# A change to a kernel

A Trainium2 kernel in Tile. Each change is traced through the code before it is run; then its result is given, and at the end why.

## The inputs

From the reference program:

~~~python
D_MODEL = 1024
BATCH = 1
SEQ = 128
DEPTH = 1
DEC_BATCH = 1
DEC_SEQ = 1024
PAST_LEN = 128
GRID_W = 64
N_ATT_HEADS = 8
DIFF_HEAD_DIM = 64
V_HEAD_DIM = 2 * DIFF_HEAD_DIM
QK_WIDTH = N_ATT_HEADS * 2 * DIFF_HEAD_DIM
D_ATT = N_ATT_HEADS * V_HEAD_DIM
D_LRU = 1024
N_LRU_BLOCKS = 8
LRU_BLOCK = D_LRU // N_LRU_BLOCKS
CONV_WIDTH = 4
LRU_C = 8.0
D_MIX = D_ATT + D_LRU
SPLITS = (QK_WIDTH, 2 * QK_WIDTH, 2 * QK_WIDTH + D_ATT, 2 * QK_WIDTH + 2 * D_ATT, 2 * QK_WIDTH + 2 * D_ATT + D_LRU)
D_IN_TOTAL = 2 * QK_WIDTH + 2 * D_ATT + 2 * D_LRU
ROPE_BASE = 10000.0
Q_BLOCK = 128
EPS = 1e-6
kernel_name = "hybrid_diffattn_rglru_prefix_step"
_drawn_inputs = setup_inputs
def setup_inputs(seed: int = 0) -> dict:
    key = jax.random.key(seed)
    ks = jax.random.split(key, 32)
    f32 = jnp.float32
    nrm = lambda k, s, sc: jax.random.normal(k, s, f32) * sc
    a0 = jax.random.uniform(ks[20], (DEPTH, 2, D_LRU), f32, 0.9, 0.999)
    s0 = a0 ** (1.0 / LRU_C)
    return {
        "x_prompt": nrm(ks[0], (BATCH, SEQ, D_MODEL), 1.0),
        "x_sample": nrm(ks[1], (DEC_BATCH, DEC_SEQ, D_MODEL), 1.0),
        "cache_k": nrm(ks[2], (DEC_BATCH, DEPTH, PAST_LEN, N_ATT_HEADS, 2 * DIFF_HEAD_DIM), 1.0),
        "cache_v": nrm(ks[3], (DEC_BATCH, DEPTH, PAST_LEN, N_ATT_HEADS, V_HEAD_DIM), 1.0),
        "state_lru": nrm(ks[4], (DEC_BATCH, DEPTH, 2, D_LRU), 0.5),
        "c": nrm(ks[5], (DEC_BATCH, D_MODEL), 1.0),
        "c_ctx": nrm(ks[6], (D_MODEL,), 1.0),
        "w_ada": nrm(ks[7], (DEPTH, D_MODEL, 3 * D_MODEL), 0.5 * D_MODEL ** -0.5),
        "b_ada": nrm(ks[8], (DEPTH, 3 * D_MODEL), 0.02),
        "g_pre": 1.0 + nrm(ks[9], (DEPTH, D_MODEL), 0.02),
        "w_in": nrm(ks[10], (DEPTH, D_MODEL, D_IN_TOTAL), D_MODEL ** -0.5),
        "lambda_q1": nrm(ks[11], (DEPTH, DIFF_HEAD_DIM), 0.1),
        "lambda_k1": nrm(ks[12], (DEPTH, DIFF_HEAD_DIM), 0.1),
        "lambda_q2": nrm(ks[13], (DEPTH, DIFF_HEAD_DIM), 0.1),
        "lambda_k2": nrm(ks[14], (DEPTH, DIFF_HEAD_DIM), 0.1),
        "g_subln": 1.0 + nrm(ks[15], (DEPTH, V_HEAD_DIM), 0.02),
        "conv_w": nrm(ks[16], (DEPTH, CONV_WIDTH, D_LRU), CONV_WIDTH ** -0.5),
        "conv_b": nrm(ks[17], (DEPTH, D_LRU), 0.02),
        "w_rgate": nrm(ks[18], (DEPTH, 2, N_LRU_BLOCKS, LRU_BLOCK, LRU_BLOCK), LRU_BLOCK ** -0.5),
        "b_rgate": nrm(ks[19], (DEPTH, 2, D_LRU), 0.02),
        "w_igate": nrm(ks[21], (DEPTH, 2, N_LRU_BLOCKS, LRU_BLOCK, LRU_BLOCK), LRU_BLOCK ** -0.5),
        "b_igate": nrm(ks[22], (DEPTH, 2, D_LRU), 0.02),
        "lru_lambda": jnp.log(s0) - jnp.log1p(-s0),
        "w_out": nrm(ks[23], (DEPTH, D_MIX, D_MODEL), D_MIX ** -0.5),
        "g_post": 1.0 + nrm(ks[24], (DEPTH, D_MODEL), 0.02),
    }
def setup_inputs(seed=0):
    import zlib
    import numpy as np
    out = dict(_drawn_inputs(seed))
    spreads = {}
    factors = {'cache_k': 8.0,
     'cache_v': 8.0,
     'state_lru': 3.653,
     'g_pre': 2.991,
     'lambda_q1': 3.533,
     'lambda_k1': 8.0,
     'lambda_q2': 8.0,
     'lambda_k2': 8.0,
     'g_subln': 26.343,
     'b_rgate': 8.0,
     'b_igate': 7.495,
     'g_post': 22.65}
    for name, (base, spread) in spreads.items():
        noise = np.random.default_rng([zlib.crc32(name.encode()), seed]).standard_normal(out[name].shape)
        drawn = base * np.exp(spread * noise) if base else spread * noise
        out[name] = __import__('jax').numpy.asarray(drawn.astype(out[name].dtype))
    for name, factor in factors.items():
        out[name] = (out[name] * factor).astype(out[name].dtype)
    return out
~~~

## The kernel

This version passes the check below. Parts that the changes do not touch are left out, as marked.

~~~python
from contextlib import ExitStack
import numpy as np
import concourse.bass as bass
import concourse.tile as tile
from concourse import mybir
from concourse._compat import with_exitstack
from concourse.masks import make_identity
F32 = mybir.dt.float32
F32R = mybir.dt.float32r
F16 = mybir.dt.float16
I32 = mybir.dt.int32
AF = mybir.ActivationFunctionType
ALU = mybir.AluOpType
AX = mybir.AxisListType
PSUM = bass.MemoryType.PSUM
DRAM = bass.MemoryType.DRAM
P = 128
D = 1024
KT = D // P
NH = 8
HD = 64
CTX = 128
LAT = 1024
T = CTX + LAT
CH = 384
NCH = T // CH
KEYS = CTX + LAT
NT = T // P
UW = 1158
UC = UW // 3
ULAT = 130
EPS = 1e-6
SC = 32.0
# ... lines 34 to 40 stand in the diff
    for count, a, b in SPANS:
        done, phase = 0, 0
        for n in range(a, b + 1):
            left = count - done
            want = count * (n + 1 - a) / (b + 1 - a) - done
            first = 1 if phase == 3 else 0
            if phase == 0:
                second = 3
            elif phase == 3:
                second = 3 if want > 3.0 else 2
            else:
                second = 4 - phase
            second = left - first if n == b else min(second, left - first)
            out[n] = (first, second)
            done += first + second
            phase = (phase + first + second) % 4
        assert done == count, (count, done)
    return out
GRANULES = _granules()
LAG = 4
VSC = 2.0 ** 14
VEC_LAYOUT = [
    ("b_ada", 24), ("g_pre", 8), ("conv_w", 32), ("conv_b", 8), ("b_rgate", 16),
    ("b_igate", 16), ("lru_lambda", 16), ("state_lru", 16), ("g_subln", 1), ("cond", 16),
]
VEC_OFF = {}
_o = 0
for _n, _w in VEC_LAYOUT:
    VEC_OFF[_n] = (_o, _o + _w)
    _o += _w
NVEC = _o
@with_exitstack
def hybrid_step_kernel(ctx: ExitStack, tc: tile.TileContext, io):
    nc = tc.nc
    V, S, G, PE = nc.vector, nc.scalar, nc.gpsimd, nc.tensor
    const = ctx.enter_context(tc.tile_pool(name="const", bufs=1))
    dr = ctx.enter_context(tc.tile_pool(name="dr", bufs=1, space=DRAM))
    def f(ap):
        return ap.bitcast(F32)
    def move(out, in_):
        nc.sync.dma_start(out=f(out), in_=f(in_))
    def split_lo(eng, lo, val, hi):
        eng.tensor_tensor(out=lo, in0=val, in1=f(hi), op=ALU.subtract)
# ... lines 84 to 87 left out
    qs = [dr.tile([P, 3, T], F32R, name=f"qs{h}") for h in range(NH)]
    ks = dr.tile([P, 2, NH, T + CTX], F32R, name="ks")
    vs = [dr.tile([P, 2, 2, 10, P], F16, name=f"vs{i}") for i in range(NH // 2)]
    sgs = [dr.tile([P, T], F32, name=f"sgs{h}") for h in range(NH)]
    mixg = [dr.tile([P, len(g), 2, T], F32R, name=f"mix{i}") for i, g in enumerate(GROUPS)]
    mix = {kt: mixg[i][:, j] for i, g in enumerate(GROUPS) for j, kt in enumerate(g)}
# ... lines 94 to 103 left out
    G.memset(onesf, 1.0)
    G.memset(epsc, EPS)
    make_identity(nc, ident)
    epsh = const.tile([P, NH], F32, name="epsh")
# ... lines 108 to 121 left out
            V.tensor_scalar(out=yi, in0=x.bitcast(I32), scalar1=1, scalar2=None, op0=ALU.logical_shift_right)
        elif k == 2:
            V.tensor_scalar(out=yi, in0=yi, scalar1=-1, scalar2=0x5F3759DF, op0=ALU.mult, op1=ALU.add)
        elif k == 3:
            V.tensor_scalar(out=x, in0=x, scalar1=-0.5, scalar2=None, op0=ALU.mult)
        elif k % 3 == 1:
            V.tensor_tensor(out=t, in0=y, in1=y, op=ALU.mult)
        elif k % 3 == 2:
            V.tensor_tensor(out=t, in0=t, in1=x, op=ALU.mult)
        else:
            V.scalar_tensor_tensor(out=y, in0=t, scalar=1.5, in1=y, op0=ALU.add, op1=ALU.mult)
    NEWTON = range(1, 13)
    tiles = [(h, i) for h in range(NH - 1) for i in range(NT)] + [(NH - 1, i) for i in (3, 4, 5, 6, 7, 8, 1, 2, 0)]
    NTL = len(tiles)
    kts, vts, qts, ots, kqs, st = {}, {}, {}, {}, {}, {}
    wo_raws = {}
    def load_wo(kt, half):
        wo_raws[kt, half] = kp.tile([P, 512], F32, tag="wor", name=f"wor{kt}_{half}", bufs=4)
        nc.sync.dma_start(out=wo_raws[kt, half], in_=io["w_out"][kt * P:(kt + 1) * P, half * 512:(half + 1) * 512])
    wos = {}
    def split_wo(kt, half, eng=G):
        wh = kp.tile([P, 512], F32R, tag="woh", name=f"woh{kt}_{half}", bufs=8)
        wl = kp.tile([P, 512], F32R, tag="wol", name=f"wol{kt}_{half}", bufs=8)
        S.copy(out=wh, in_=wo_raws[kt, half])
        split_lo(eng, wl, wo_raws[kt, half], wh)
        wos[kt, half] = (wh, wl)
    def load_k(h, mp):
        if mp == 0:
            kts[h] = kp.tile([P, 2, T + CTX], F32R, tag="kt", name=f"kt{h}")
        move(out=kts[h][:, mp], in_=ks[:, mp, h])
    def load_v(h):
        vts[h] = kp.tile([P, 2, 10, P], F16, tag="vt", name=f"vt{h}")
# ... lines 154 to 160 stand in the diff
        def big(name):
            return psa.tile([P, 3, 512], F32, tag="big", name=name)
        def small(name):
            return psa.tile([P, 512], F32, tag="small", name=name, bufs=5)
        hp = pa.enter_context(tc.tile_pool(name="hp", bufs=1))
        hTh = [hp.tile([P, T], F32R, name=f"hTh{k}") for k in range(KT)]
        hTl = [hp.tile([P, T], F32R, name=f"hTl{k}") for k in range(KT)]
        wp = pa.enter_context(tc.tile_pool(name="wp", bufs=2))
        order = []
        for pr in range(4):
            for m in range(2):
                order += [(16 + pr, m), (20 + pr, m)]
        for pr in range(4):
            order += [(b + pr, m) for b in (0, 4, 8) for m in range(2)]
        for pr in range(4):
            order += [(12 + pr, m) for m in range(2)]
        raws, wts = {}, {}
        cnt = {"load": 0, "split": 0, "tick": 0}
        def w_load():
            i = cnt["load"]
            if i < len(order):
                pair, m = order[i]
                raws[i] = wp.tile([P, KT, P], F32, tag="wraw", name=f"wraw{i}", bufs=3)
                nc.sync.dma_start(out=raws[i], in_=io["w_in"][2 * pair + m])
                cnt["load"] += 1
        def w_split():
            i = cnt["split"]
            if i < len(order):
                pair, m = order[i]
                if m == 0:
                    wts[pair] = tuple(wp.tile([P, 2, KT, P], F32R, tag=t, name=f"{t}{pair}") for t in ("whi", "wlo"))
                hi, lo = wts[pair]
                S.copy(out=hi[:, m], in_=raws[i])
                split_lo(G, lo[:, m], raws[i], hi[:, m])
# ... lines 195 to 197 left out
        def after(d, fn):
            later.setdefault(cnt["tick"] + d, []).append(fn)
        def tick():
            cnt["tick"] += 1
            for fn in later.pop(cnt["tick"], []):
                fn()
        def chunk(acc, pair, m, j, k0=0, k1=KT):
            hi, lo = wts[pair]
            c = slice(j * CH, (j + 1) * CH)
            for k in range(k0, k1):
                mm3(acc[:, :CH], hi[:, m, k], lo[:, m, k], hTh[k][:, c], hTl[k][:, c], k == 0, k == KT - 1)
        with ExitStack() as stp:
            sp = stp.enter_context(tc.tile_pool(name="sp", bufs=1))
            sw = stp.enter_context(tc.tile_pool(name="sw", bufs=2))
# ... lines 212 to 221 left out
            xt = [sp.tile([P, T], F32, name=f"xt{k}") for k in range(KT)]
# ... lines 223 to 245 left out
            qsum = sp.tile([P, T], F32, name="qsum")
            xc = sp.tile([P, NT], F32, name="xc0")
            yc = sp.tile([P, NT], F32, name="yc0")
            tcol = sp.tile([P, NT], F32, name="tc0")
# ... lines 250 to 271 left out
            def normed(k):
                V.tensor_tensor(out=xt[k].rearrange("p (j c) -> p j c", j=3), in0=xt[k].rearrange("p (j c) -> p j c", j=3),
                                in1=rb[:, :, :CH], op=ALU.mult)
            def modulate(k, eng=V):
                for w, a, b in ((1, 0, CTX), (0, CTX, T)):
                    if eng is V:
                        V.tensor_scalar(out=xt[k][:, a:b], in0=xt[k][:, a:b], scalar1=sc1[:, w, k:k + 1],
                                        scalar2=sh1[:, w, k:k + 1], op0=ALU.mult, op1=ALU.add)
                    else:
                        S.activation(out=xt[k][:, a:b], in_=xt[k][:, a:b], func=AF.Identity, scale=sc1[:, w, k:k + 1],
                                     bias=sh1[:, w, k:k + 1])
                S.copy(out=hTh[k], in_=xt[k])
            def h_lo(k):
                split_lo(V if k in (0, 3, 4, 6, 7) else G, hTl[k], xt[k], hTh[k])
            def sqsum(k):
                sq = qsum if k == 0 else sw.tile([P, T], F32, tag="sq", name=f"sq{k}", bufs=2)
                S.activation(out=sq, in_=xt[k], func=AF.Square)
                if k:
                    V.tensor_tensor(out=qsum, in0=qsum, in1=sq, op=ALU.add)
# ... lines 291 to 297 left out
            for t in range(NT):
                PE.matmul(ssq[:, t:t + 1], lhsT=qsum[:, t * P:(t + 1) * P], rhs=onesf[:, 0:1], start=True, stop=True)
            V.tensor_scalar(out=xc, in0=ssq[:, :NT], scalar1=1.0 / D, scalar2=EPS, op0=ALU.mult, op1=ALU.add)
            for k in NEWTON:
# ... lines 302 to 305 left out
            for t in range(NT):
# ... lines 307 to 388 left out
        for t_ in xp:
            G.memset(t_[:, 0:1], 0.0)
            G.memset(t_[:, 129:131], 0.0)
            G.memset(t_[:, 1155:UW + 3], 0.0)
        def x_evac(n, j, acc):
            x_ = xp[n % 2]
            if j == 0:
                S.copy(out=x_[:, 1:1 + CTX], in_=acc[:, :CTX])
                S.copy(out=x_[:, 131:131 + CH - CTX], in_=acc[:, CTX:CH])
            else:
                S.copy(out=x_[:, 131 + j * CH - CTX:131 + (j + 1) * CH - CTX], in_=acc[:, :CH])
# ... lines 400 to 423 left out
        def split_u(n):
            b = blk[n]
            b["ul"] = lp.tile([P, UW], F32R, tag="ul", name=f"ul{n}", bufs=1)
            split_lo(G, b["ul"], b["u"], b["uh"])
        def gate(n, d, kind):
            b = blk[n]
            gwh, gwl = b["gw"]
            ga = big(f"ga{n}_{d}_{kind}")
            for j in range(3):
                c = slice(j * UC, (j + 1) * UC)
                mm3(ga[:, j, :UC], gwh[:, kind + d], gwl[:, kind + d], b["uh"][:, c], b["ul"][:, c], True, True)
            b0 = VEC_OFF["b_igate" if kind else "b_rgate"][0] + 8 * d + n
            gs = lp.tile([P, UW], F32, tag=f"gs{kind}", name=f"gs{n}_{d}_{kind}")
            S.activation(out=gs.rearrange("p (j c) -> p j c", j=3), in_=ga[:, :, :UC], func=AF.Sigmoid,
                         bias=vec[:, b0:b0 + 1])
            b[d, kind] = gs
        def decays(n):
            b = blk[n]
            for d in range(2):
                sidx = 8 * d + n
                b["a", d] = lp.tile([P, UW], F32, tag="a", name=f"a{n}_{d}")
                S.activation(out=b["a", d], in_=b[d, 0], func=AF.Exp, scale=spn[:, sidx:sidx + 1])
                S.activation(out=b[d, 0], in_=b[d, 0], func=AF.Tanh, scale=spp[:, sidx:sidx + 1])
        def weights(n):
            b = blk[n]
            for d in range(2):
                w_ = b["w", d] = lp.tile([P, UW], F32, tag="w", name=f"w{n}_{d}")
                V.tensor_tensor(out=w_, in0=b["a", d], in1=b["a", d], op=ALU.mult)
                V.scalar_tensor_tensor(out=w_, in0=w_, scalar=1.0, in1=b[d, 0], op0=ALU.add, op1=ALU.mult)
        def gated(n, d):
            b = blk[n]
            G.tensor_tensor(out=b[d, 2], in0=b[d, 2], in1=b["u"], op=ALU.mult)
# ... lines 456 to 470 left out
        def silu(pool, tag, name, accs):
            sg = pool.tile([P, T], F32, tag=tag, name=name)
            for j in range(NCH):
                S.activation(out=sg[:, j * CH:(j + 1) * CH], in_=accs[j][:, :CH], func=AF.Sigmoid)
            return sg
        def silu_mult(sg, accs):
            for j in range(NCH):
                c = slice(j * CH, (j + 1) * CH)
                V.tensor_tensor(out=sg[:, c], in0=accs[j][:, :CH], in1=sg[:, c], op=ALU.mult)
        def both(n):
            hf, hb = blk[n]["w", 0], blk[n]["w", 1]
            for a, b in ((0, CTX), (ULAT, ULAT + LAT)):
                G.tensor_tensor(out=hf[:, a:b], in0=hf[:, a:b], in1=hb[:, a:b], op=ALU.add)
        def mixed(n):
            sg, hf = blk[n]["sg"], blk[n]["w", 0]
            for a, b, o in ((0, CTX, 0), (CTX, T, ULAT - CTX)):
                V.tensor_tensor(out=sg[:, a:b], in0=sg[:, a:b], in1=hf[:, a + o:b + o], op=ALU.mult)
        def mix_split(n):
            sg = blk[n]["sg"]
            mh = lp.tile([P, T], F32R, tag="a", name=f"lmh{n}")
            ml = lp.tile([P, T], F32R, tag="a", name=f"lml{n}")
            V.tensor_copy(out=mh, in_=sg)
            split_lo(G, ml, sg, mh)
            blk[n]["mix"] = (mh, ml)
        def mix_send(n):
            for i, m in enumerate(blk.pop(n)["mix"]):
                move(out=mix[KT + n][:, i], in_=m)
        def qk_evac(t_, which, j, acc):
            S.activation(out=t_[:, j * CH:(j + 1) * CH], in_=acc[:, :CH], func=AF.Copy, scale=1.0 if which else HD ** -0.5)
        def next_chunk(n, j):
            if n + 1 < NH:
                acc = small(f"x{n + 1}_{j}")
                chunk(acc, 16 + (n + 1) // 2, (n + 1) % 2, j)
                x_evac(n + 1, j, acc)
            else:
                if j == 0:
                    blk["q0"] = lp.tile([P, T], F32, tag="u", name="qfq0")
                qk_chunk(0, 0, blk["q0"], j)
        def qk_chunk(which, h, t_, j):
            acc = small(f"{'qk'[which]}{h}_{j}")
# ... lines 511 to 515 left out
        for n in range(NH):
# ... lines 517 to 530 left out
            for j in range(NCH):
                acc = small(f"g{n}_{j}")
                chunk(acc, 20 + n // 2, n % 2, j)
                gaccs.append(acc)
                if j == 0 and n + 1 < NH:
# ... lines 536 to 544 left out
            gate(n, 0, 0)
# ... lines 546 to 550 left out
            gate(n, 1, 0)
# ... lines 552 to 555 left out
            gate(n, 0, 2)
# ... lines 557 to 559 left out
            gate(n, 1, 2)
        def finish_state():
            nc.sync.dma_start(out=io["o_state"], in_=stout)
        p = NH - 1
# ... lines 564 to 575 left out
        def split_store(t_, w_, name, tags=("a", "w")):
            hi = lp.tile([P, T], F32R, tag=tags[0], name=f"hi{name}")
            lo = lp.tile([P, T], F32R, tag=tags[1], name=f"lo{name}")
            S.copy(out=hi[:, :w_], in_=t_)
            split_lo(G, lo[:, :w_], t_, hi[:, :w_])
            return hi[:, :w_], lo[:, :w_]
        def cached_keys():
            ck = lp.tile([P, NH * P], F32, tag="xp", name="ck")
            nc.sync.dma_start(out=ck, in_=io["cache_kT"].rearrange("p h c -> p (h c)"))
            cks = split_store(ck, NH * P, "ck")
            def send():
                for mp in range(2):
                    for part in range(2):
                        r = 64 * (mp ^ part)
                        move(out=ks[r:r + 64, mp, :, T:],
                             in_=cks[part][64 * mp:64 * mp + 64].rearrange("p (h c) -> p h c", h=NH))
# ... lines 592 to 600 left out
        def qk_block(which, h):
# ... lines 602 to 607 left out
            else:
                t_ = lp.tile([P, T], F32, tag="u", name=f"qf{name}")
# ... lines 610 to 623 left out
            def halves(tags=("a", "w")):
                d["hl"] = split_store(t_, T, name, tags)
            def send():
                hi, lo = d["hl"]
                if which == 0:
                    for m2 in range(2):
                        for r in (slice(0, 64), slice(64, 128)):
                            move(out=qs[h][r, m2], in_=hi[64 * m2:64 * m2 + 64])
                    move(out=qs[h][:, 2], in_=lo)
                else:
                    for mp in range(2):
                        for part, val in enumerate((hi, lo)):
                            r = 64 * (mp ^ part)
                            move(out=ks[r:r + 64, mp, h, 0:T], in_=val[64 * mp:64 * mp + 64])
# ... lines 638 to 640 left out
        def v_block(pr):
            vf = [lp.tile([P, 10, P], F32, tag="gs0", name=f"vf{pr}_{m}") for m in range(2)]
# ... lines 643 to 649 left out
            for t in range(NT):
                acc = small(f"v{pr}_{t}")
                a3 = acc[:, :2 * P].rearrange("p (m c) -> p m c", m=2)
                c = slice(t * P, (t + 1) * P)
# ... lines 654 to 685 left out
            def halves():
                d["v16"] = []
                for m in range(2):
                    v16 = lp.tile([P, 2, 10, P], F16, tag="gs2", name=f"v16_{pr}_{m}")
                    S.activation(out=v16[:, 0], in_=vf[m], func=AF.Copy, scale=sgv[:, m:m + 1])
# ... lines 691 to 702 left out
        def gate_step(i):
            half, k = divmod(i, KT)
            c = slice(half * 512, (half + 1) * 512)
# ... lines 706 to 721 left out
                    b_ = lp.tile([2, 2, 512], F32, tag="gw", name=f"gb{half}", bufs=1)
                    nc.sync.dma_start(out=b_[:, 0], in_=io["b_gate"][:, c].to_broadcast([2, 512]))
                    nc.sync.dma_start(out=b_[:, 1], in_=io["g_post"][:, c].to_broadcast([2, 512]))
                    V.tensor_tensor(out=b_[:, 0], in0=acc[0:2], in1=b_[:, 0], op=ALU.add)
                    V.tensor_tensor(out=b_[:, 0], in0=b_[:, 0], in1=b_[:, 1], op=ALU.mult)
                    nc.sync.dma_start(out=gate_d[:, c], in_=b_[:, 0])
            after(2, split)
            after(4, mult)
        for i in range(2 * KT):
            after(20 + 4 * i, (lambda i=i: gate_step(i)))
        for pr in range(NH // 2):
            for which in range(2):
                for m in range(2):
                    qk_block(which, 2 * pr + m)
            v_block(pr)
        def g_block(pool, h):
            gaccs = []
            for j in range(NCH):
                acc = small(f"ga{h}_{j}")
                chunk(acc, 12 + h // 2, h % 2, j)
                gaccs.append(acc)
                if j == 0:
                    w_split()
                tick()
            sg = silu(pool, "sg", f"sg{h}", gaccs)
            silu_mult(sg, gaccs)
            after(1, lambda: (nc.scalar if h == NH - 1 else nc.sync).dma_start(out=sgs[h], in_=sg))
        g_block(lp, 0)
        for _ in range(3):
            tick()
        lp_.close()
        kp = ctx.enter_context(tc.tile_pool(name="kp", bufs=2, side="right", reuse_waits="tile"))
# ... lines 754 to 760 stand in the diff
            load_wo(kt, 0)
        for h in range(1, NH):
            g_block(gp_, h)
            if h in (2, 4):
                for kt in GROUPS[0]:
                    split_wo(kt, h // 4)
                    if h == 2:
                        load_wo(kt, 1)
        tick()
    with ExitStack() as pb:
        psb = pb.enter_context(tc.tile_pool(name="psb", bufs=2, space=PSUM))
        kb = pb.enter_context(tc.tile_pool(name="kb", bufs=1, reuse_waits="tile"))
        op = pb.enter_context(tc.tile_pool(name="op", bufs=1, reuse_waits="tile"))
        acc_o = [op.tile([P, D], F32, name=f"acc{t}") for t in range(NT)]
        def big(name):
            return psb.tile([P, 3, 512], F32, tag="big", name=name)
        def small(name, tag):
            return psb.tile([P, 512], F32, tag=tag, name=name, bufs=1)
        lts = {}
        def load_lt(g, t):
            lts[g, t] = op.tile([P, 4, 2, P], F32R, tag="lt", name=f"lt{g}_{t}", bufs=4)
            move(out=lts[g, t].rearrange("p k s c -> p (k s) c"),
                 in_=mixg[g][:, :, :, t * P:(t + 1) * P].rearrange("p k s c -> p (k s) c"))
        def load_lt_pair(ts):
            tile_ = op.tile([P, 2, 4, P], F32R, tag="lt", name=f"lt3_{ts[0]}", bufs=4)
            for a, t in enumerate(ts):
                move(out=tile_[:, a], in_=mixg[3][:, :, :, t * P:(t + 1) * P].rearrange("p k s c -> p (k s) c"))
                lts[3, t] = tile_[:, a].rearrange("p (k s) c -> p k s c", k=2)
        def out_mm(po, g, t, half, i):
            lt, kts_ = lts[g, t], GROUPS[g]
            wh, wl = wos[kts_[i], half]
# ... lines 792 to 795 left out
        def out_mms_last(po, t, half):
            tc_ = slice(t * P, (t + 1) * P)
            for kt in (6, 7):
                m = last[kt]
                wh, wl = wos[kt, half]
                mm3(po, m[:, 0, tc_], m[:, 1, tc_], wh, wl, False, kt == 7)
# ... lines 802 to 807 left out
        last = {}
        def geom(i):
            return (0, CTX) if i == 0 else (CTX, KEYS)
        def scores(n, mp, between=None):
            h, i = tiles[n]
            key0, nk = geom(i)
            if mp == 0:
                st[n] = {"mx": kb.tile([P, 2], F32, tag="mx", name=f"mx{n}", bufs=4),
                         "sm": kb.tile([P, 1], F32, tag="sm", name=f"sm{n}", bufs=4)}
                if n % NT == 0:
                    kqs[h] = kb.tile([P, NT], F32, tag="kq", name=f"kq{h}", bufs=3)
            d = st[n]
            total = d["sm"] if mp else kqs[h][:, i:i + 1]
            w_ = min(CH, nk)
            sps = big(f"s{n}_{mp}")
            rows = slice(64 * mp, 64 * mp + 64)
            qt, kt_ = qts[h, i], kts[h]
            for j in range(nk // w_):
                c = slice(key0 + j * w_, key0 + (j + 1) * w_)
                PE.matmul(sps[:, j, :w_], lhsT=qt[:, mp], rhs=kt_[:, mp, c], start=True, stop=False)
                PE.matmul(sps[:, j, :w_], lhsT=qt[rows, 2], rhs=kt_[rows, mp, c], start=False, stop=True)
# ... lines 829 to 834 left out
            e_ = kb.tile([P, KEYS], F32, tag=f"e{mp}", name=f"e{n}_{mp}", bufs=2)
# ... lines 836 to 838 left out
        def recip(n):
            d = st[n]
            h, i = tiles[n]
            d["fa"] = kb.tile([P, 1], F32, tag="fa", name=f"fa{n}", bufs=4)
            V.reciprocal(out=d["fa"], in_=d["sm"])
            V.scalar_tensor_tensor(out=d["fa"], in0=d["fa"], scalar=lam, in1=kqs[h][:, i:i + 1], op0=ALU.mult,
                                   op1=ALU.mult)
        def combine(n):
            d = st[n]
            h, i = tiles[n]
            nk = geom(i)[1]
            e0, e1 = d["e", 0], d["e", 1]
            V.scalar_tensor_tensor(out=e1, in0=e1, scalar=d["fa"], in1=e0, op0=ALU.mult, op1=ALU.subtract)
            a16 = kb.tile([P, 2 * KEYS], F16, tag="a16", name=f"a16_{n}", bufs=2)
            S.copy(out=a16[:, 0:nk], in_=e1)
            G.tensor_tensor(out=a16[:, nk:2 * nk], in0=e1, in1=a16[:, 0:nk], op=ALU.subtract)
            d["t16"] = kb.tile([P, 2 * NT, P], F16, tag="t16", name=f"t16_{n}", bufs=5)
            nc.sync.dma_start_transpose(out=d["t16"][:, :2 * nk // P], in_=a16[:, :2 * nk])
        def pv(n):
            h, i = tiles[n]
            nkt = geom(i)[1] // P
            if n % NT == 0:
                ots[h] = kb.tile([P, T], F32, tag="ot", name=f"ot{h}", bufs=2)
            vt, t16 = vts[h], st[n]["t16"]
            acc = small(f"pv{n}", "pv")
            for j in range(nkt):
                vj = 0 if i == 0 else j + 1
                mm3(acc[:, :P], vt[:, 0, vj], vt[:, 1, vj], t16[:, j], t16[:, nkt + j], j == 0, j == nkt - 1)
            S.copy(out=ots[h][:, i * P:(i + 1) * P], in_=acc[:, :P])
            del st[n]
        heads = {}
        def head(h):
            heads[h] = {"y": kb.tile([P, NT], F32, tag="y_", name=f"y_{h}", bufs=2),
                        "tt": kb.tile([P, NT], F32, tag="tt", name=f"tt{h}", bufs=2),
                        "xc": kb.tile([P, NT], F32, tag="xc", name=f"xc{h}", bufs=2)}
# ... lines 874 to 882 stand in the diff
            else:
                S.activation(out=sq, in_=ot, func=AF.Square)
            kq, tt = kqs[h][:, t0:t1], d["tt"][:, t0:t1]
            V.tensor_tensor(out=tt, in0=kq, in1=kq, op=ALU.mult)
            V.tensor_scalar(out=tt, in0=tt, scalar1=epsh[:, h:h + 1], scalar2=None, op0=ALU.mult)
        def sums(h, t0, t1):
            d = heads[h]
            so = small(f"so{h}_{t0}", "pv")
            for j in range(t1 - t0):
                PE.matmul(so[:, j:j + 1], lhsT=d["sq"][:, j * P:(j + 1) * P], rhs=onesf[:, 0:1], start=True, stop=True)
            V.scalar_tensor_tensor(out=d["xc"][:, t0:t1], in0=so[:, :t1 - t0], scalar=1.0 / P, in1=d["tt"][:, t0:t1],
                                   op0=ALU.mult, op1=ALU.add)
        def root(h, k, t0, t1):
            d = heads[h]
            newton(k, d["xc"][:, t0:t1], d["y"][:, t0:t1], d["tt"][:, t0:t1])
        def scale(h, j):
            d = heads[h]
            rp = small(f"rp{h}_{j}", "pv")
            for i in range(3):
                PE.matmul(rp[:, i * P:(i + 1) * P], lhsT=d["y"][:, 3 * j + i:3 * j + i + 1].to_broadcast([P, P]), rhs=ident,
                          start=True, stop=True)
            ot = ots[h][:, j * CH:(j + 1) * CH]
            V.scalar_tensor_tensor(out=ot, in0=ot, scalar=gsub, in1=rp[:, :CH], op0=ALU.mult, op1=ALU.mult)
        def gate(h, eng, c):
            ot = ots[h][:, c]
            eng.tensor_tensor(out=ot, in0=ot, in1=heads[h]["sg"][:, c], op=ALU.mult)
        def store(h, eng, mo, c):
            ot = ots[h][:, c]
# ... lines 911 to 944 stand in the diff
        def before(n, fn):
            early.setdefault(n, []).append(fn)
        hs = (0, 1)
        turn = [(t, hf) for hf in hs for t in range(3)]
        turn += [(t, hf) for t in range(3, 6) for hf in hs]
        turn += [(t, hf) for hf in hs for t in range(6, NT)]
        units = [(g, t, hf) for g in range(3) for t, hf in turn]
        stream = [(x, i) for x in units for i in range(4)]
        first_at, when = {}, {}
        pos = 0
        for n in sorted(GRANULES):
            for x, i in stream[pos:pos + sum(GRANULES[n])]:
                first_at.setdefault(x, n)
                when[x] = n
            pos += sum(GRANULES[n])
        for hf in hs:
            for g in range(1, 4):
                kts_ = GROUPS[g] if g < 3 else (4, 5, 6, 7)
                q = when[g - 1, NT - 1, hf]
                for i, kt in enumerate(kts_):
# ... lines 965 to 995 stand in the diff
        cur = {"pos": 0}
        def granules(count):
            for (g, t, half), i in stream[cur["pos"]:cur["pos"] + count]:
                if i == 0:
                    evac()
                    cur["po"] = small(f"po{g}_{t}_{half}", "po")
                out_mm(cur["po"], g, t, half, i)
                if i == 3:
                    pending.append((cur["po"], g == 0, t, half))
            cur["pos"] += count
            if pending and pending[0][1] and count < 2:
                evac()
        def evac():
            for x in pending:
                out_evac(*x)
            del pending[:]
        def period(n):
            here = GRANULES.get(n, (0, 0))
            evac()
# ... lines 1015 to 1022 stand in the diff
                    elif n % NT == 6:
                        load_v(h + 1)
                scores(n, 0, lambda: granules(here[0]))
            evac()
# ... lines 1027 to 1035 stand in the diff
            if n < NTL:
                scores(n, 1)
            granules(here[1])
            run(sched.get(n, []))
        for n in range(NTL):
            period(n)
        torder = [i for _, i in tiles[-NT:]]
        gb = {}
        res, fin = {}, {}
        def residual(t):
            k = torder.index(t)
            tag = f"e{k % 2}" if k < 4 else "t16"
            xr = kb.tile([P, D], F32, tag=tag, name=f"xr{t}", bufs=2 if k < 4 else 5)
            nc.sync.dma_start(out=xr, in_=io["x_prompt"] if t == 0 else io["x_sample"][(t - 1) * P:t * P])
            res[t] = xr
        def gate_rows():
            gb["t"] = kp.tile([P, 2, D], F32, tag="kt", name="gb")
            for w in range(2):
                nc.sync.dma_start(out=gb["t"][:, w], in_=gate_d[w:w + 1].to_broadcast([P, D]))
            gb["junk"] = kp.tile([P, D], F32, tag="vt", name="junk")
        def finish_stats(t):
            ss = kb.tile([P, 1], F32, tag="mx", name=f"ss{t}", bufs=4)
            S.activation(out=gb["junk"], in_=acc_o[t], func=AF.Square, accum_out=ss)
            rt = kb.tile([P, 1], F32, tag="sm", name=f"frt{t}", bufs=4)
            S.activation(out=rt, in_=ss, func=AF.Sqrt, scale=1.0 / D, bias=epsc)
            og = kb.tile([P, D], F32, tag="a16", name=f"og{t}", bufs=2)
            G.tensor_tensor(out=og, in0=acc_o[t], in1=gb["t"][:, 1 if t == 0 else 0], op=ALU.mult)
            fin[t] = (ss, rt, og)
        def finish(t):
            ss, rt, og = fin.pop(t)
            xr = res.pop(t)
            r0 = kb.tile([P, 1], F32, tag="fa", name=f"r0{t}", bufs=4)
            V.reciprocal(out=r0, in_=rt)
            V.tensor_scalar(out=ss, in0=ss, scalar1=1.0 / D, scalar2=EPS, op0=ALU.mult, op1=ALU.add)
            V.tensor_tensor(out=ss, in0=ss, in1=r0, op=ALU.mult)
            V.scalar_tensor_tensor(out=ss, in0=ss, scalar=-0.5, in1=r0, op0=ALU.mult, op1=ALU.mult)
            V.scalar_tensor_tensor(out=r0, in0=ss, scalar=1.5, in1=r0, op0=ALU.add, op1=ALU.mult)
            V.scalar_tensor_tensor(out=xr, in0=og, scalar=r0, in1=xr, op0=ALU.mult, op1=ALU.add)
            nc.sync.dma_start(out=io["o_p"] if t == 0 else io["o_s"][(t - 1) * P:t * P], in_=xr)
        openp = {}
        def opened(half):
            b = big(f"open{half}")
            for a, t in enumerate(torder[:3]):
                openp[t, half] = b[:, a]
                out_mms(b[:, a], 3, t, half)
        def closed(t):
            for half in hs:
                out_mms_last(openp[t, half], t, half)
                out_evac(openp[t, half], False, t, half)
            finish_stats(t)
        bank = {"i": 0}
        def whole_unit(t, half):
            b = bank["i"] = bank["i"] + 1
            po = big(f"tb{b}")[:, 0] if b % 3 else small(f"tb{b}", "po")
            out_mms(po, 3, t, half)
            out_mms_last(po, t, half)
            out_evac(po, False, t, half)
        for i, kt in enumerate((4, 5, 6, 7)):
# ... lines 1094 to 1119 stand in the diff
                whole_unit(t, half)
            finish_stats(t)
            finish(torder[k + 2])
        finish(torder[-1])
def _rope_tables():
    half = HD // 2
    nf = half // 2
    inv = (np.float32(10000.0) ** (-np.arange(nf, dtype=np.float32) * np.float32(2.0) / np.float32(half))).astype(np.float32)
    t = np.arange(LAT)
    row = (t // GRID_W).astype(np.float32)
    col = (t % GRID_W).astype(np.float32)
    tab = np.zeros((2, P, LAT), np.float32)
    for p in range(P):
        d = p % HD
        pos = row if d < half else col
        ang = pos * inv[d % nf]
        tab[0, p] = np.cos(ang)
        tab[1, p] = np.sin(ang) * np.float32(-1.0 if (d % half) < nf else 1.0)
    return tab
_OUTS = [("o_p", (CTX, D)), ("o_s", (LAT, D)), ("o_k", (CTX, D)), ("o_v", (CTX, D)), ("o_state", (P, 16))]
def _layouts(inputs):
    a = {k: np.asarray(v) for k, v in inputs.items()}
    fm = lambda v, n: v.reshape(n, P).T
    cond = np.stack([a["c"].reshape(KT, P), a["c_ctx"].reshape(KT, P)], axis=1).reshape(2 * KT, P).T
    parts = {
        "b_ada": fm(a["b_ada"], 24), "g_pre": fm(a["g_pre"], 8), "conv_w": fm(a["conv_w"], 32),
        "conv_b": fm(a["conv_b"], 8), "b_rgate": fm(a["b_rgate"], 16), "b_igate": fm(a["b_igate"], 16),
        "lru_lambda": fm(a["lru_lambda"], 16), "state_lru": fm(a["state_lru"], 16),
        "g_subln": fm(a["g_subln"], 1), "cond": cond,
    }
    xp, xs = a["x_prompt"].reshape(CTX, D), a["x_sample"].reshape(LAT, D)
    xT = np.concatenate([xp, xs], axis=0).T.reshape(KT, P, T).transpose(1, 0, 2)
    out = {
        "vecs": np.concatenate([parts[n] for n, _ in VEC_LAYOUT], axis=1),
# ... lines 1154 to 1162 left out
        "cache_kT": a["cache_k"].reshape(CTX, NH, P).transpose(2, 1, 0),
        "cache_v": a["cache_v"].reshape(CTX, D),
        "w_rgate": a["w_rgate"].reshape(2, NH, P, P),
        "w_igate": a["w_igate"].reshape(2, NH, P, P),
# ... lines 1167 to 1169 left out
def kernel(**inputs):
# ... lines 1171 to 1184 left out
    got = {name: r[f"out_{name}_dram"] for name, _ in _OUTS}
    state = np.ascontiguousarray(got["o_state"].T.reshape(1, 1, 2, D))
    return (got["o_p"].reshape(1, CTX, D), got["o_s"].reshape(1, LAT, D),
            got["o_k"].reshape(1, 1, CTX, NH, P), got["o_v"].reshape(1, 1, CTX, NH, P), state)
~~~

## The check

Each version is built for the chip and then run in the instruction-level simulator with its race detector on. The run must end, and the outputs must be finite and agree with the reference within bounds. A version can fail by a data race, a semaphore race, a deadlock, NaN or inf, wrong values, a read of memory that it has not written, or a refusal by the build. The simulator fills memory that was never written with NaN and refuses most reads of bytes that still belong to an earlier tile. Tile gives a tile its slot at its first write; tiles of one tag take their slots in the order in which the code first writes them, while other ready work may be reordered; a deadlock over slots is found when the kernel is built.

## Change 1, to the kernel above

~~~diff
--- before.py
+++ after.py
@@ -34,7 +34,6 @@
 LAM_INIT = 0.2
 GRID_W = 64
 GROUPS = [(8, 9, 10, 11), (12, 13, 14, 15), (0, 1, 2, 3), (4, 5)]
-DELAYS = (0, 1, 1, 2, 2, 3, 4, 5)
 SPANS = ((144, 0, 48), (72, 49, 71))
 def _granules():
     out = {}
@@ -154,7 +153,7 @@
         nc.sync.dma_start(out=vts[h], in_=vs[h // 2][:, h % 2])
     def load_q(n):
         h, i = tiles[n]
-        qts[h, i] = kp.tile([P, 3, P], F32R, tag="qt", name=f"qt{h}_{i}", bufs=5)
+        qts[h, i] = kp.tile([P, 3, P], F32R, tag="qt", name=f"qt{h}_{i}", bufs=4)
         move(out=qts[h, i], in_=qs[h][:, :, i * P:(i + 1) * P])
     with ExitStack() as pa:
         psa = pa.enter_context(tc.tile_pool(name="psa", bufs=1, space=PSUM))
@@ -754,7 +753,7 @@
         gp_ = pa.enter_context(tc.tile_pool(name="gp", bufs=2, reuse_waits="tile"))
         for n in range(2):
             load_k(0, n)
-        for n in range(4):
+        for n in range(3):
             load_q(n)
         load_v(0)
         for kt in GROUPS[0]:
@@ -874,9 +873,9 @@
         def gates(h):
             heads[h]["sg"] = kb.tile([P, T], F32, tag="x2", name=f"sga{h}")
             nc.sync.dma_start(out=heads[h]["sg"], in_=sgs[h])
-        def squares(h, sq, t0, t1):
+        def squares(h, t0, t1):
             d = heads[h]
-            d["sq"] = sq
+            sq = d["sq"] = kb.tile([P, (t1 - t0) * P], F32, tag="sq", name=f"osq{h}_{t0}")
             ot = ots[h][:, t0 * P:t1 * P]
             if h < NH - 1:
                 G.tensor_tensor(out=sq, in0=ot, in1=ot, op=ALU.mult)
@@ -911,34 +910,59 @@
             S.copy(out=mo[:, 0, c], in_=ot)
             split_lo(eng, mo[:, 1, c], ot, mo[:, 0, c])
         whole = slice(0, T)
-        def head_end(h):
+        def head_plan(h):
+            b = NT * h + LAG
+            order = (1, 2, 0) if h == NH - 1 else (0, 1, 2)
             d = {}
-            def begin():
-                head(h)
-                gates(h)
+            at_period(b + 2, lambda: head(h))
+            for k, j in enumerate(order):
+                third = (lambda j=j: squares(h, 3 * j, 3 * j + 3)), (lambda j=j: sums(h, 3 * j, 3 * j + 3))
+                if h == NH - 1:
+                    lasts[j] = third
+                    if k == 0:
+                        at_period(b + 3, third[0])
+                        at_period(b + 4, (lambda j=j: last_root(j)))
+                        at_period(b + 5, (lambda j=j: last_end(j)))
+                else:
+                    at_period(b + 3 * k + 3, third[0])
+                    at_period(b + 3 * k + 4, third[1])
+            if h == NH - 1:
+                return
+            def store_to():
                 if h < NH - 2:
                     d["mo"] = kb.tile([P, 2, T], F32R, tag="mo", name=f"amo{h}")
-                    squares(h, f(d["mo"][:, 0]), 0, NT)
                 else:
-                    squares(h, kb.tile([P, T], F32, tag="mo", name=f"osq{h}"), 0, NT)
-            def end(eng):
-                if h < NH - 2:
-                    store(h, eng, d["mo"], whole)
-                else:
-                    last[h] = kp.tile([P, 2, T], F32R, tag="kt", name=f"mix{h}")
-                    store(h, eng, last[h], whole)
-            steps = [(0, begin), (1, lambda: sums(h, 0, NT))]
-            steps += [(2, (lambda k=k: root(h, k, 0, NT))) for k in NEWTON]
-            steps += [(3 + j, (lambda j=j: scale(h, j))) for j in range(3)]
-            steps += [(5, lambda: gate(h, G, whole)), (6, lambda: end(G))]
+                    d["mo"] = last[h] = kp.tile([P, 2, T], F32R, tag="kt", name=f"mix{h}")
+                store(h, G, d["mo"], whole)
+            before(b + 8, lambda: gates(h))
+            fast = h in (3, 5, 6)
+            for k in NEWTON:
+                at_period(b + 10 + (0 if fast or k < 7 else 1), (lambda k=k: root(h, k, 0, NT)))
+            if fast:
+                at_period(b + 11, lambda: scale(h, 0))
+                before(b + 12, lambda: scale(h, 1))
+                at_period(b + 12, lambda: scale(h, 2))
+                e = b + 12
+            else:
+                for j in range(3):
+                    at_period(b + 12 + j, (lambda j=j: scale(h, j)))
+                e = b + 14
+            at_period(e, lambda: gate(h, G, whole))
+            at_period(e + 1, store_to)
             if h < NH - 2:
-                steps += [(7, lambda: move(out=mix[h], in_=d["mo"]))]
-            return steps
-        def third(j):
-            h, t0, t1, c = NH - 1, 3 * j, 3 * j + 3, slice(j * CH, (j + 1) * CH)
-            return ([(lambda: squares(h, kp.tile([P, CH], F32, tag="qt", name=f"osq7_{j}", bufs=5), t0, t1))],
-                    [(lambda: sums(h, t0, t1))] + [(lambda k=k: root(h, k, t0, t1)) for k in NEWTON],
-                    [(lambda: scale(h, j)), (lambda: gate(h, V, c)), (lambda: store(h, V, last[h], c))])
+                at_period(e + 2, lambda: move(out=mix[h], in_=d["mo"]))
+        lasts = {}
+        def last_root(j):
+            lasts[j][1]()
+            for k in NEWTON:
+                root(NH - 1, k, 3 * j, 3 * j + 3)
+        def last_end(j):
+            c = slice(j * CH, (j + 1) * CH)
+            if NH - 1 not in last:
+                last[NH - 1] = kb.tile([P, 2, T], F32R, tag="mo", name="mix7")
+            scale(NH - 1, j)
+            gate(NH - 1, V, c)
+            store(NH - 1, V, last[NH - 1], c)
         sched, early = {}, {}
         def at_period(n, fn):
             sched.setdefault(n, []).append(fn)
@@ -965,31 +989,24 @@
                     before(q - 3 + i if hf == 0 else when[g - 1, NT - 1, 0] + 2 + i // 2, (lambda kt=kt, hf=hf: load_wo(kt, hf)))
                     if q + 3 < NTL:
                         at_period(q + i, (lambda kt=kt, hf=hf: split_wo(kt, hf)))
-        firsts, lasts = {}, {}
+        firsts, ends = {}, {}
         for g, t, hf in units:
             firsts.setdefault((g, t), first_at[g, t, hf])
-            lasts[g, t] = when[g, t, hf]
+            ends[g, t] = when[g, t, hf]
         seq = sorted(firsts, key=lambda k: (firsts[k], k))
         for i, k in enumerate(seq):
-            free = lasts[seq[i - 4]] + 1 if i >= 4 else -2
+            free = ends[seq[i - 4]] + 1 if i >= 4 else -2
             n = max(free, firsts[k] - 3)
             assert n < firsts[k], (k, n, firsts[k])
             before(n, (lambda k=k: load_lt(*k)))
         for a, ts in enumerate(((3, 4), (5, 6), (7, 8), (0, 1))):
-            before(max(65 + a, lasts[seq[len(seq) - 4 + a]] + 1), (lambda ts=ts: load_lt_pair(ts)))
+            before(max(65 + a, ends[seq[len(seq) - 4 + a]] + 1), (lambda ts=ts: load_lt_pair(ts)))
         def run(fns):
             for fn in fns:
                 fn()
-        thirds = {}
-        def begin_last():
-            head(NH - 1)
-            last[NH - 1] = kb.tile([P, 2, T], F32R, tag="mo", name="mix7")
-            for j in range(3):
-                thirds[j] = third(j)
-        at_period(NTL - 2, lambda: (begin_last(), run(thirds[1][0])))
-        before(NTL - 1, lambda: gates(NH - 1))
-        at_period(NTL - 1, lambda: run(thirds[1][1]))
-        at_period(NTL, lambda: run(thirds[1][2]))
+        for h in range(NH):
+            head_plan(h)
+        before(NTL, lambda: gates(NH - 1))
         for n in range(-6, 0):
             run(early.get(n, []) + sched.get(n, []))
         pending = []
@@ -1015,8 +1032,8 @@
             run(early.get(n, []))
             if n < NTL:
                 h = n // NT
-                if n and n + 3 < NTL:
-                    load_q(n + 3)
+                if n and n + 2 < NTL:
+                    load_q(n + 2)
                 if h + 1 < NH:
                     if n % NT in (2, 4):
                         load_k(h + 1, (n % NT - 2) // 2)
@@ -1027,9 +1044,6 @@
             m = n - LAG
             if 0 <= m < NTL:
                 pv(m)
-                if m % NT == NT - 1 and m < NTL - 1:
-                    for delay, fn in head_end(m // NT):
-                        at_period(n + 1 + (DELAYS[delay] if m // NT in (3, 5, 6) else delay), fn)
             if 0 <= n - 1 < NTL:
                 recip(n - 1)
                 combine(n - 1)
@@ -1094,26 +1108,26 @@
             split_wo(kt, 1, V if i % 2 else G)
         period(NTL)
         opened(0)
-        run(thirds[2][0])
+        lasts[2][0]()
         period(NTL + 1)
         gate_rows()
         opened(1)
-        run(thirds[2][1])
+        last_root(2)
         period(NTL + 2)
         for t in torder[:4]:
             residual(t)
         closed(torder[0])
-        run(thirds[2][2])
+        last_end(2)
         period(NTL + 3)
-        run(thirds[0][0])
+        lasts[0][0]()
         closed(torder[1])
         finish(torder[0])
-        run(thirds[0][1])
+        last_root(0)
         load_lt_pair((2,))
         for t in torder[4:]:
             residual(t)
         closed(torder[2])
-        run(thirds[0][2])
+        last_end(0)
         finish(torder[1])
         for k, t in enumerate(torder[3:]):
             for half in hs:
~~~

### Trace

1. Hunks in order.
 - `DELAYS` is removed.
 - Tag `qt` goes from 5 slots to 4, the prologue loads 3 tiles instead of 4, and the lookahead goes from n + 3 to n + 2.
 - `squares` makes its own tile under a new tag `sq` in `kb`, [P, (t1-t0)*P] F32, one slot.
 - `head_end`, `third` and `begin_last` become `head_plan`, `last_root` and `last_end`, touching tags `mo`, `x2`, `kt`, `sq`, `y_`, `tt`, `xc` and PSUM tag `pv`.
 - The dictionary `lasts` of unit ends is renamed `ends`.
 - `period` loses the dynamic `head_end` scheduling.
 - The tail calls `lasts[j][0]`, `last_root` and `last_end`.

2. Names. Could a removed name still be read? `DELAYS` was used only in the removed lines of `period`, and every printed `thirds` in the tail is replaced. The load loops read `ends`. `lasts = {}` is now only the dictionary of thirds. `head_plan` calls `at_period` and `before`, and is called after both exist. The lambdas bind `j=j` and `k=k`, and `h` is a parameter. Closed.

3. `qt`. The prologue loads 0, 1, 2. Period 0 loads nothing because of `if n and n + 2 < NTL`, period 1 loads 3, period 2 loads 4, period 36 loads 38, and period 69 loads 71. Does any tile arrive after its use? Tile n + 2 is emitted in period n, and every index 0..71 is covered once. With four slots, tile n + 2 takes the slot of tile n - 2, whose scores were emitted two periods earlier. The `osq7` tiles that shared the tag are gone. Closed.

4. Space. `qt` gives back 3 * 128 * 4 = 1536 bytes per partition, and `sq` takes 384 * 4 = 1536. `mo`, `x2` and `kt` keep their largest shapes. The net change is zero.

5. When are the squares' inputs ready? `pv(m)` runs in period m + 4, so with b = 9h + 4 the tiles of third k are written in periods b + 3k to b + 3k + 2. `squares` runs at b + 3k + 3 and `sums` at b + 3k + 4, both from `sched`, after that period's `pv`.
 - Head 0 (b = 4): squares at 7, 10, 13; sums at 8, 11, 14.
 - Head 3 (b = 31): squares at 34, 37, 40; sums at 35, 38, 41.
 - Head 6 (b = 58): squares at 61, 64, 67; sums at 62, 65, 68.

 `head(h)` runs at b + 2, so `d["tt"]` and `d["xc"]` exist. The `kqs` columns of each third were completed by scores at least four periods earlier.

6. Single-slot `sq`. Is it overwritten before its matmuls read it? The next `squares` comes three periods after the previous one, and `sums` stands between them. From head 0 to head 1: squares at 13, sums at 14, next squares at 16. A slot is given at first write, after the previous tile's readers, so GpSimd waits only for older matmuls. `sums` indexes `j * P` for j = 0..2, inside 384 columns. Each column of `so` is one complete start/stop matmul. Closed.

7. Root order. Third 2's `sums` and the first `root` steps share period b + 10. Does a root read `xc` too early? `sched` lists are appended in registration order, and the `for k, j` loop registers `sums` first. Slow heads run k 1..6 at b + 10 and 7..12 at b + 11, then scale at b + 12, 13, 14. Fast heads run all steps at b + 10, scale 0 at b + 11, scale 1 early in b + 12, scale 2 at its end, then the gate in that same list. `xc` and `tt` have all nine columns by then.

8. Lifetimes with fixed slots.
 - `x2`, one slot: head 0's DMA at 12, its gate at 18, head 1's DMA at 21. Head 6: DMA at 66, gate at 70, head 7's DMA at 72.
 - `ot`, two slots: head h's last reader is the store, at b + 15 at the latest, and `ots[h + 2]` is first written at b + 18.
 - `mo`, one slot: head 4 stores at 55 and moves at 56. Head 5 stores at 62 and moves at 63. `mix7` is first written at 72.
 - `y_`, `tt` and `xc`, two slots: `head(h + 2)` comes at b + 20, after the last use, at b + 14 at the latest.

9. DRAM hand-off. Is `mix` written before it is loaded? `mix[3]` moves at 31 + 12 + 2 = 45. Group 2 begins at stream position 144, the first item of period 49, so its earliest `load_lt` is in the early list of period 46. `mix[5]` moves at 63 and `mix[4]` at 56; `load_lt_pair` begins at 65 or later. The write is emitted before each read.

10. Head 7, tile order 3..8, 1, 2, 0, b = 67.
 - Third 1: `pv` at 67, 68, 69; squares at 70; `last_root(1)` at 71; gate load in the early list of 72, which runs although n = NTL; `last_end(1)` in the sched of 72.
 - Third 2: `pv` at 70, 71, 72; squares after period 72; root after 73; end after 74.
 - Third 0: `pv` at 73, 74, 75; squares after 75; root and end follow.

 Does the tail read `last[7]` before it is written? `closed(3)` needs third 1, done at 72. `whole_unit(6)` follows `last_end(2)`, and the units of tiles 1, 2, 0 follow `last_end(0)`. `last[6]` is stored at period 71, into the `kt` slot of head 6's keys, whose scores ended at 62. `gb` then takes the other slot, free after scores of period 71.

11. Deadlock through PSUM `pv`, one slot. Each `so` and `rp` gets its Vector reader in the same function that writes it, and each `pv` its Scalar copy. No reader waits for a later tile of that tag. Scale 1 in an early list also closes itself before `scores`.

12. Operands. `squares` runs on GpSimd from SBUF to SBUF, and on ScalarE for head 7. The Trainium skill's PSUM page bars GpSimd from PSUM; `ot`, `sq` and `sg` are all SBUF. The fp32 `sq` feeds a fp32 matmul as before.

13. Weighing. No printed line leaves a column unwritten, reuses a slot ahead of its readers or forms a cycle. The riskiest new access is the one-slot `sq` shared by thirds of successive heads, closed by `sums` at b + 3k + 4 before the next `squares` two periods later. The tightest hand-off, `mix[3]` at 45 against 46, also holds. The forecast is that the version passes.

Verdict before the run: it passes the check (chance of passing: 90 in 100).

### Result

The version passed the check.

## Why change 1 passed

A near version read memory that it had not written, or went out of bounds:

~~~text
RuntimeError: Attempt to read data for sbuf tensor tt7_11793 (id: 1249) accessed memory that's potentially conflicting with
  - tt5_10322 (line 871, id: 1068)
~~~

From that version to this one:

~~~diff
--- before.py
+++ after.py
@@ -922,6 +922,6 @@
                     if k == 0:
                         at_period(b + 3, third[0])
-                        at_period(b + 4, lambda: last_root(j))
-                        at_period(b + 5, lambda: last_end(j))
+                        at_period(b + 4, (lambda j=j: last_root(j)))
+                        at_period(b + 5, (lambda j=j: last_end(j)))
                 else:
                     at_period(b + 3 * k + 3, third[0])
~~~

The fragile spot is the late call inside `for k, j in enumerate(order)`. For head 7, `order` is (1, 2, 0), and only k = 0 schedules calls, while j is 1. Those calls run at periods 71 and 72, long after the loop has left j at 0. `(lambda j=j: last_root(j))` freezes 1, so `lasts[1][1]` runs `sums(7, 3, 6)`. It reads columns 3 to 5 of `tt7`, which `squares(7, 3, 6)` wrote at period 70.

The near version had `lambda: last_root(j)`, which looks j up when called and finds 0. It therefore runs `sums(7, 0, 3)`, whose `in1=d["tt"][:, t0:t1]` reads columns 0 to 2 of `tt7`. Nothing has written those by then: their squares come from `lasts[0][0]()` in the tail, and the `root` steps that also write `tt` follow `sums`. Tag `tt` has `bufs=2`, so `tt7` takes the slot of `tt5`, and the unwritten columns still hold `tt5` bytes. That is the pair in the message: a read of `tt7_11793` against `tt5_10322`.

The rule is Python's late binding in the code, together with the check's refusal of bytes that belong to an earlier tile. In the passing version the tail writes columns 0 to 2 through `lasts[0][0]()` before it calls `last_root(0)`.

On a chip. No chip run of this version is shown, and a pass in the simulator leaves that open.

The trace in hindsight. The forecast was right. Step 2 decided it with "The lambdas bind `j=j`", and step 10 gave the consequence: third 1 has squares at 70, root at 71 and end at 72. Neither step followed what an unbound j would read, and step 13 ranked the one-slot `sq` as the riskiest access instead. The recounted periods hold: b = 67 for head 7, `mix[3]` moved at 45 against a load no earlier than 46, `mo` written at 55, 62 and 72. The pass settles, for the simulator only, the doubts on `qt`, `sq`, `x2` and `pv` slots.

To carry over. When a loop registers callbacks that run after it ends, check that each callback binds its loop variable at definition, and trace which columns a late-bound final value would read before they are written.
